# Gated block of long convolution, depthwise convolution and cross-attention for two sequences

A Trainium2 kernel in Tile, and a series of changes to it. Each change is traced through the code, then its result is given.

The first phase normalises and transposes each sequence into `xt`, then runs one TensorE projection per column listed in the entries of `seq` over four token blocks. Queued background closures compute keys and values, the depthwise convolution and the filter between projections, and results go to DRAM tiles such as `UU`, `QS` and `XF`. The second phase interleaves `stage_a` transform steps with 16 `attention` blocks, using the `woh` and `wol` tiles as scratch, and from the last two blocks on runs `stage_b`, which loads `w_out` into those same tiles after the last block. The third phase applies the inverse transform, the output projection as split high and low parts, the residual and the final norm. Slots of tagged pools and the framework's access tracking of SBUF, PSUM and DRAM tiles order the engines and queues.

## The inputs

The reference program's inputs, by name, type and shape:

~~~text
x_prompt: float32 [1, 2048, 1024]
x_sample: float32 [1, 2048, 1024]
mem_prompt: float32 [1, 256, 1024]
mem_sample: float32 [1, 256, 1024]
norm_g: float32 [1, 1024]
mem_norm_g: float32 [1, 1024]
w_in: float32 [1, 1024, 3328]
hy_short_w: float32 [1, 3, 1536]
hy_short_b: float32 [1, 1536]
hy_f_w1: float32 [1, 33, 64]
hy_f_b1: float32 [1, 64]
hy_f_fr1: float32 [1, 64]
hy_f_w2: float32 [1, 64, 64]
hy_f_b2: float32 [1, 64]
hy_f_fr2: float32 [1, 64]
hy_f_w3: float32 [1, 64, 64]
hy_f_b3: float32 [1, 64]
hy_f_fr3: float32 [1, 64]
hy_f_w4: float32 [1, 64, 1024]
hy_skip: float32 [1, 512]
cf_dw_w: float32 [1, 31, 256]
cf_dw_b: float32 [1, 256]
cf_ln_g: float32 [1, 256]
cf_ln_b: float32 [1, 256]
xa_w_kv: float32 [1, 1024, 512]
w_out: float32 [1, 1024, 1024]
final_g: float32 [1024]
~~~

## The kernel

This version passes the check below.

~~~python
import math
from collections import deque
from contextlib import ExitStack
import numpy as np
import concourse.bass as bass
import concourse.tile as tile
from concourse import mybir
from concourse._compat import with_exitstack
F32 = mybir.dt.float32
F32R = mybir.dt.float32r
BF16 = mybir.dt.bfloat16
AF = mybir.ActivationFunctionType
ALU = mybir.AluOpType
AX = mybir.AxisListType
P = 128
L = 2048
D = 1024
KC = D // P
NB = 4
TB = 512
EPS = 1e-6
CK = 31
CH = CK // 2
MAGIC = 12582912.0
C1, C2, C3 = 6.28125, 0.0019350051879882812, 3.0199159819e-07
PI_SAFE = 3.1415925
COL_X0, COL_X1, COL_V, COL_ZH = 0, 512, 1024, 1536
COL_CV, COL_CG, COL_ZC, COL_Q, COL_ZX = 2048, 2304, 2560, 2816, 3072
def _tables():
    f32 = np.float32
    n = np.arange(L, dtype=f32)
    t = (n / f32(L - 1)).astype(f32)
    step = (np.arange(16, dtype=f32) / f32(15)).astype(f32)
    bands = (f32(1e-4) * (f32(1) - step) + f32(15) * step).astype(f32)
    ang = ((f32(2.0 * math.pi / L) * bands)[None, :] * n[:, None]).astype(f32)
    z = np.concatenate([t[:, None], np.cos(ang), -np.sin(ang)], axis=1).astype(f32)
    lo, hi = math.log(1e-2) / 1.5, math.log(1e-2) / 0.3
    s = (np.arange(512, dtype=f32) / f32(511)).astype(f32)
    deltas = np.abs(f32(lo) * (f32(1) - s) + f32(hi) * s).astype(f32)
    n1 = np.arange(64)
    n2 = np.arange(64)
    m = 64 * n1[:, None] + n2[None, :]
    pos = np.where(m < L, m, (2 * L - m) % L)
    zt = np.zeros((66, 64, 32), f32)
    zt[:33] = z[pos[:32].T].transpose(2, 0, 1)
    zt[33:] = z[pos[32:].T].transpose(2, 0, 1)
    negt = -t[pos].reshape(64, 32, 2).transpose(2, 0, 1).reshape(128, 32)
    k1 = np.arange(64)
    phi = 2 * np.pi * ((m[:32, :, None] * k1[None, None, :]) % 4096) / 4096
    c, sn = np.cos(phi), np.sin(phi)
    t1 = np.zeros((2, 2, 32, 32, 2, 2, 64))
    for q in range(2):
        cq, sq = c[:, q::2], sn[:, q::2]
        t1[0, q, :, :, q, 0], t1[0, q, :, :, q, 1] = cq, -sq
        t1[1, q, :, :, q, 0], t1[1, q, :, :, q, 1] = sq, cq
    t4 = np.zeros((2, 64, 64, 2, 32))
    ct, st = c.transpose(2, 1, 0) / 4096, sn.transpose(2, 1, 0) / 4096
    t4[0, :, :, 0], t4[1, :, :, 0] = ct, -st
    t4[0, :, :, 1], t4[1, :, :, 1] = st, ct
    kk = np.arange(32)
    ph = 2 * np.pi * ((m[:, :, None] * kk[None, None, :]) % 4096) / 4096
    tf = np.zeros((2, 64, 32, 2, 2, 32))
    for q in range(2):
        tf[q, :, :, q, 0], tf[q, :, :, q, 1] = np.cos(ph)[:, q::2], -np.sin(ph)[:, q::2]
        tf[q, :, :, q, 1, 0] = ((-1.0) ** n1)[:, None]
    psi = 2 * np.pi * ((n2[:, None] * n2[None, :]) % 64) / 64
    cp, sp = np.cos(psi), np.sin(psi)
    def s2(cc, ss):
        return np.block([[cc, -ss], [ss, cc]])
    def s3(cc, ss):
        return np.block([[cc, ss], [-ss, cc]])
    cpr, spr = cp[:, ::-1], sp[:, ::-1]
    kz = s2(cp, sp)
    kz[64:] = 0
    th = 2 * np.pi * n2[:, None] / 128
    kh = np.zeros((128, 128))
    kh[64:, :64] = np.cos(th) * cp - np.sin(th) * sp
    kh[64:, 64:] = -np.cos(th) * sp - np.sin(th) * cp
    stab = np.stack([s2(cp, sp), s2(cpr, spr), s3(cp.T, sp.T), s3(cpr.T, spr.T), kz, kh], axis=1)
    out = {
        "zt": zt.reshape(66, L), "negt": negt, "delta": np.tile(deltas[None], (128, 1)),
        "t1": t1.reshape(128, 32, 256), "t4": t4.reshape(128, 64, 64), "tf": tf.reshape(128, 32, 128),
        "stab": stab, "ident": np.eye(128),
    }
    return {k: np.ascontiguousarray(v, dtype=f32) for k, v in out.items()}
@with_exitstack
def kernel_body(ctx: ExitStack, tc: tile.TileContext, a: dict):
    nc = tc.nc
    LEAD, BR, FR, PF = 8, 7, 1.0, 0
    NBT, F5, F2, ML = 6, 2, 3, 0
    PS = bass.MemoryType.PSUM
    xs = (a["x_prompt"], a["x_sample"])
    mems = (a["mem_prompt"], a["mem_sample"])
    outs = (a["y0"], a["y1"])
    dram = ctx.enter_context(tc.tile_pool(name="dram", bufs=1, space=bass.MemoryType.DRAM))
    HD = [[dram.tile([P, L + 2 * CH], F32, name=f"hd{g}{c}") for c in range(2)] for g in range(2)]
    SZ = [[dram.tile([P, L], F32, name=f"sz{g}{c}") for c in range(2)] for g in range(2)]
    QS = [[dram.tile([2, 64, 2, L], F32R, name=f"qs{g}{c}") for c in range(2)] for g in range(2)]
    ZX = [[dram.tile([P, L], F32, name=f"zx{g}{c}") for c in range(2)] for g in range(2)]
    KB = [dram.tile([P, 2048], F32R, name=f"kb{g}") for g in range(2)]
    VT = [dram.tile([P, 1536], F32R, name=f"vt{g}") for g in range(2)]
    YN = [[dram.tile([P, L], F32, name=f"yn{g}{c}") for c in range(2)] for g in range(2)]
    UU = dram.tile([32, 4, P, 2, 64], F32, name="uu")
    GG = dram.tile([32, 4, P, 2, 64], F32, name="gg")
    XF = dram.tile([64, 2, 33, 512], F32, name="xf")
    X1 = dram.tile([64, 2, 65, 512], F32, name="x1d")
    AA = dram.tile([64, 2, 65, 512], F32, name="aa")
    const = ctx.enter_context(tc.tile_pool(name="const", bufs=1))
    tiny = ctx.enter_context(tc.tile_pool(reuse_waits="tile", name="tiny", bufs=4))
    ident = const.tile([P, P], F32, name="ident")
    va = const.tile([P, 70], F32, name="va")
    vb = const.tile([P, 68], F32, name="vb")
    nc.gpsimd.dma_start(ident, a["ident"])
    nc.gpsimd.dma_start(va, a["va"])
    ones = const.tile([P, P], F32R, name="ones")
    one = const.tile([P, 1], F32, name="one")
    nc.gpsimd.memset(one, 1.0 / 256)
    nc.scalar.copy(ones, one.broadcast_to([P, P]))
    wf = const.tile([P, 384], F32, name="wf")
    dk = const.tile([P, TB + 32], F32, name="dk")
    eps = const.tile([P, 1], F32, name="eps")
    nc.gpsimd.memset(eps, EPS)
    mhalf = const.tile([P, 1], F32, name="mhalf")
    nc.gpsimd.memset(mhalf, -0.5)
    cnt = [0]
    def nm(s):
        cnt[0] += 1
        return f"{s}_{cnt[0]}"
    def psum(c, **tags):
        pools = {t: c.enter_context(tc.tile_pool(reuse_waits="tile", name=nm("ps" + t), bufs=b, space=PS)) for t, b in tags.items()}
        def mk(t):
            return lambda: pools[t].tile([P, TB], F32, tag=t, name=nm(t))
        return [mk(t) for t in tags]
    bgq, fq = deque(), deque()
    def bg(n, q=bgq):
        for _ in range(min(n, len(q))):
            q.popleft()()
    def split(hi, lo, src, sub_eng=None):
        nc.scalar.copy(hi, src)
        (sub_eng or nc.gpsimd).tensor_tensor(lo, src, hi.bitcast(F32), op=ALU.subtract)
    def rstd_of(src, junk):
        ss = tiny.tile([P, 1], F32, tag="ss", name=nm("ss"))
        nc.scalar.activation(junk, src, AF.Square, accum_out=ss)
        nc.vector.tensor_scalar(ss, ss, 1.0 / D, EPS, op0=ALU.mult, op1=ALU.add)
        nc.gpsimd.tensor_tensor(ss, ss, mhalf, op=ALU.pow)
        return ss
    with ExitStack() as c1:
        pj, tr, ms = psum(c1, pj=2, tr=2, ms=4)
        xtp = c1.enter_context(tc.tile_pool(reuse_waits="tile", name="xtp", bufs=4))
        bigp = c1.enter_context(tc.tile_pool(reuse_waits="tile", name="bigp", bufs=3))
        wp = c1.enter_context(tc.tile_pool(reuse_waits="tile", name="wp", bufs=8))
        smp = c1.enter_context(tc.tile_pool(reuse_waits="tile", name="smp", bufs=6))
        bgp = c1.enter_context(tc.tile_pool(reuse_waits="tile", name="bgp", bufs=2))
        def big(n=2048, dt=F32):
            return bigp.tile([P, n], dt, tag="big", name=nm("big"))
        def sm(n=TB, dt=F32):
            return smp.tile([P, n], dt, tag="sm", name=nm("sm"))
        def bt(n=TB, dt=F32):
            return bgp.tile([P, n], dt, tag="bg", name=nm("bg"), bufs=NBT)
        def ft(n=TB):
            return bgp.tile([P, n], F32, tag=f"f{n}", name=nm("f"), bufs=F5 if n == TB else F2)
        def cf_background(g):
            def start(st, b, c):
                hb = bt(TB + 2 * CH)
                nc.sync.dma_start(hb, HD[g][c][:, b * TB:b * TB + TB + 2 * CH])
                acc = bt()
                nc.gpsimd.tensor_scalar(acc, hb[:, 0:TB], vb[:, c:c + 1], vb[:, 62 + c:63 + c],
                                        op0=ALU.mult, op1=ALU.add)
                st["h", c], st["a", c] = hb, acc
            def tap(st, c, k):
                nc.vector.scalar_tensor_tensor(
                    st["a", c], st["h", c][:, k:k + TB], vb[:, 2 * k + c:2 * k + c + 1], st["a", c],
                    op0=ALU.mult, op1=ALU.add)
            def mean(src):
                mp = ms()
                for c in range(2):
                    hi, lo = bt(TB, F32R), bt(TB, F32R)
                    split(hi, lo, src[c])
                    nc.tensor.matmul(mp, ones, hi, start=c == 0, stop=False)
                    nc.tensor.matmul(mp, ones, lo, start=False, stop=c == 1)
                return mp
            def center(st):
                mp = mean([st["a", c] for c in range(2)])
                for c in range(2):
                    nc.vector.tensor_tensor(st["a", c], st["a", c], mp, op=ALU.subtract)
            def var(st):
                for c in range(2):
                    st["q", c] = st["h", c][:, 0:TB]
                    nc.scalar.activation(st["q", c], st["a", c], AF.Square)
                vp = mean([st["q", c] for c in range(2)])
                nc.scalar.activation(st["q", 0], vp, AF.Sqrt, bias=eps)
            def norm(st):
                nc.vector.reciprocal(st["q", 0], st["q", 0])
            def fin(st, c):
                acc = st["a", c]
                nc.gpsimd.tensor_tensor(acc, acc, st["q", 0], op=ALU.mult)
                nc.scalar.activation(acc, acc, AF.Silu, bias=vb[:, 66 + c:67 + c], scale=vb[:, 64 + c:65 + c])
            def outp(st, b, c):
                z = st["q", 1 - c]
                nc.sync.dma_start(z, SZ[g][c][:, b * TB:(b + 1) * TB])
                acc = st["a", c]
                nc.gpsimd.tensor_tensor(acc, acc, z, op=ALU.mult)
                nc.sync.dma_start(YN[g][c][:, b * TB:(b + 1) * TB], acc)
            for b in range(NB):
                st = {}
                for c in range(2):
                    bgq.append(lambda st=st, b=b, c=c: start(st, b, c))
                for k in range(1, CK):
                    for c in range(2):
                        bgq.append(lambda st=st, c=c, k=k: tap(st, c, k))
                for f in (center, var, norm):
                    bgq.append(lambda st=st, f=f: f(st))
                bgq.append(lambda st=st, b=b: (fin(st, 0), fin(st, 1)))
                bgq.append(lambda st=st, b=b: (outp(st, b, 0), outp(st, b, 1)))
        def filter_background():
            fb = big(2048, F32R)
            w4h, w4l, h2h, h2l = (fb[:, i * TB:(i + 1) * TB] for i in range(4))
            def start():
                raw = ft()
                nc.sync.dma_start(raw, a["wf"][:, 384:896])
                split(w4h, w4l, raw)
                nc.sync.dma_start(wf, a["wf"][:, 0:384])
                nc.sync.dma_start(dk[:, 0:TB], a["delta"])
                nc.sync.dma_start(dk[:, TB:TB + 32], a["negt"])
                for t in (h2h, h2l):
                    nc.scalar.activation(t, dk[:, 0:TB], AF.Copy, scale=0.0)
            fw = (wf[0:66, 0:128], wf[:, 128:256], wf[:, 256:384])
            W = 256
            def mlp(st, b, ly):
                if ly == 0:
                    st["h"] = ft(W)
                    nc.sync.dma_start(st["h"][0:66, :], a["zt"][:, b * W:(b + 1) * W])
                h, rows = st["h"], 66 if ly == 0 else P
                ps = ms()
                nc.tensor.matmul(ps[:, 0:W], fw[ly], h[0:rows, :], start=True, stop=True)
                y = ft(W)
                nc.vector.tensor_scalar(y, ps[:, 0:W], va[:, 64 + 2 * ly:65 + 2 * ly], va[:, 65 + 2 * ly:66 + 2 * ly],
                                        op0=ALU.add, op1=ALU.mult)
                k = h
                nc.gpsimd.tensor_scalar(k, y, 1.0 / (2 * math.pi), MAGIC, op0=ALU.mult, op1=ALU.add)
                nc.gpsimd.tensor_scalar(k, k, -MAGIC, 1.0, op0=ALU.add, op1=ALU.mult)
                for cst in (C1, C2, C3):
                    nc.vector.scalar_tensor_tensor(y, k, -cst, y, op0=ALU.mult, op1=ALU.add)
                nc.gpsimd.tensor_scalar(y, y, PI_SAFE, -PI_SAFE, op0=ALU.min, op1=ALU.max)
                if ly < 2:
                    nc.scalar.activation(y, y, AF.Sin)
                    st["h"] = y
                else:
                    nc.scalar.activation(y, y, AF.Sin)
                    for q in range(2):
                        r = slice(q * 64, (q + 1) * 64)
                        hv = [t.rearrange("p (n j) -> p n j", j=64)[r, :, q * 32:(q + 1) * 32] for t in (h2h, h2l)]
                        split(hv[0], hv[1], y[r, :].rearrange("p (n j) -> p n j", n=8))
            def taps(st, b, n):
                n2p = b * 4 + n
                if n % 2 == 0:
                    st["tf"] = ft(W)
                    nc.sync.dma_start(st["tf"], a["tf"][:, n2p:n2p + 2, :].rearrange("p n k -> p (n k)"))
                pw, hs = ms(), slice(n * P, (n + 1) * P)
                nc.tensor.matmul(pw, h2h[:, hs], w4h, start=True, stop=False)
                nc.tensor.matmul(pw, h2h[:, hs], w4l, start=False, stop=False)
                nc.tensor.matmul(pw, h2l[:, hs], w4h, start=False, stop=True)
                fl = ft()
                nc.scalar.activation(fl, dk[:, 0:TB], AF.Exp, scale=dk[:, TB + n2p:TB + n2p + 1])
                nc.vector.tensor_tensor(fl, pw, fl, op=ALU.mult)
                if n2p == 0:
                    sk = ft()
                    nc.sync.dma_start(sk[0:1, 0:TB], a["hy_skip"])
                    nc.gpsimd.memset(fl[32:33, :], 0.0)
                    nc.vector.tensor_tensor(fl[0:1, :], fl[0:1, :], sk[0:1, 0:TB], op=ALU.add)
                px = ms()
                nc.tensor.matmul(px, st["tf"][:, (n % 2) * P:(n % 2 + 1) * P], fl, start=True, stop=True)
                nc.scalar.copy(fl, px)
                nc.sync.dma_start(XF[2 * n2p:2 * n2p + 2, :, 0:32, :].rearrange("n r k c -> (n r) k c"), fl)
            fq.append(start)
            for b in range(8):
                st = {}
                for ly in range(3):
                    fq.append(lambda st=st, b=b, ly=ly: mlp(st, b, ly))
                for n in range(4):
                    fq.append(lambda st=st, b=b, n=n: taps(st, b, n))
        xt = {}
        def load_x(g, tb):
            xn = []
            for h in range(2):
                xb = big().rearrange("p (s d) -> p s d", s=2)
                r0 = tb * TB + h * 256
                for s in range(2):
                    nc.sync.dma_start(xb[:, s, :], xs[g][0, r0 + s * P:r0 + (s + 1) * P, :])
                    rs = rstd_of(xb[:, s, :], sm(1024, BF16))
                    nc.vector.tensor_scalar(xb[:, s, :], xb[:, s, :], rs, None, op0=ALU.mult)
                    xn.append(xb[:, s, :])
            return xn
        def build_xt(tb, xn):
            xh = xtp.tile([P, KC, TB], F32R, tag="xh", name=nm("xh"))
            xl = xtp.tile([P, KC, TB], F32R, tag="xl", name=nm("xl"))
            for h in range(2):
                hs = slice(h * 256, (h + 1) * 256)
                for k0 in range(0, KC, 2):
                    tp = tr() if k0 % 4 else ms()
                    for j in range(4):
                        k, i = k0 + j // 2, 2 * h + j % 2
                        nc.tensor.transpose(tp[:, j * P:(j + 1) * P], xn[i][:, k * P:(k + 1) * P], ident)
                    for j in range(2):
                        k, ps = k0 + j, tp[:, j * 256:(j + 1) * 256]
                        nc.scalar.activation(xh[:, k, hs], ps, AF.Copy, scale=va[:, k:k + 1])
                        nc.vector.scalar_tensor_tensor(xl[:, k, hs], ps, va[:, k:k + 1], xh[:, k, hs].bitcast(F32),
                                                       op0=ALU.mult, op1=ALU.subtract)
            xt[tb] = (xh, xl)
        def load_w(col, first=False):
            r = []
            for h in range(2):
                raw = sm()
                nc.sync.dma_start(raw, a["win"][col // P, :, h * 512:(h + 1) * 512])
                for q in range(2):
                    hi = wp.tile([P, 256], F32R, tag="whi", name=nm("whi"))
                    lo = wp.tile([P, 256], F32R, tag="wlo", name=nm("wlo"))
                    split(hi, lo, raw[:, q * 256:(q + 1) * 256], sub_eng=nc.vector if first and q else None)
                    r.append((hi, lo))
            return r
        def proj(w, tb):
            ps = pj()
            xh, xl = xt[tb]
            for k in range(KC):
                hi, lo = (t[:, (k % 2) * P:(k % 2 + 1) * P] for t in w[k // 2])
                nc.tensor.matmul(ps, hi, xh[:, k, :], start=k == 0, stop=False)
                nc.tensor.matmul(ps, hi, xl[:, k, :], start=False, stop=False)
                nc.tensor.matmul(ps, lo, xh[:, k, :], start=False, stop=k == KC - 1)
            return ps
        LAG = 64
        def hy_conv(st, ps, ch, tb, dst=None):
            pt = sm(578)
            if tb == 0:
                nc.gpsimd.memset(pt[:, 64:65], 0.0)
            else:
                nc.gpsimd.tensor_scalar(pt[:, 0:65], st["p"][:, 512:577], 1.0, 0.0, op0=ALU.mult, op1=ALU.add)
            nc.scalar.copy(pt[:, 65:577], ps)
            if tb == NB - 1:
                nc.gpsimd.memset(pt[:, 577:578], 0.0)
            st["p"] = pt
            o, e = (LAG if tb == 0 else 0), (512 + (LAG if tb == NB - 1 else 0))
            ct = sm(576)
            w = [va[:, 16 + 12 * k + ch:17 + 12 * k + ch] for k in range(3)]
            nc.gpsimd.tensor_scalar(ct[:, o:e], pt[:, o + 1:e + 1], w[1], va[:, 52 + ch:53 + ch],
                                    op0=ALU.mult, op1=ALU.add)
            nc.vector.scalar_tensor_tensor(ct[:, o:e], pt[:, o:e], w[0], ct[:, o:e], op0=ALU.mult, op1=ALU.add)
            out = rows(ct[:, o:e]) if dst is None else scatter(dst, tb * TB - LAG + o, e - o)
            nc.vector.scalar_tensor_tensor(out, rows(pt[:, o + 2:e + 2]), w[2], rows(ct[:, o:e]),
                                           op0=ALU.mult, op1=ALU.add)
            return out, o, e
        def scatter(pm, tok, n):
            return pm.rearrange("p (b a) -> p a b", a=32)[:, tok // 64:(tok + n) // 64, :]
        def rows(ap):
            return ap.rearrange("p (a b) -> p a b", b=64)
        def perm_out(pm, dst, ch, g):
            nc.sync.dma_start(dst[:, ch, :, g, :].rearrange("n c t -> c n t"), pm.rearrange("p (n t) -> p n t", t=64))
        def gate(u, tb, cv):
            out, o, e = cv
            v = scatter(u, tb * TB - LAG + o, e - o)
            nc.gpsimd.tensor_tensor(v, v, out, op=ALU.mult)
        def hy_u(g, i):
            st = {}
            def x1(tb, ps):
                if tb == 0:
                    st["u"] = big()
                hy_conv(st, ps, 4 + i, tb, st["u"])
            def v(tb, ps):
                gate(st["u"], tb, hy_conv(st, ps, 8 + i, tb))
                if tb == NB - 1:
                    perm_out(st["u"], UU, i, g)
            return [(COL_X1 + i * P, x1), (COL_V + i * P, v)]
        def hy_g(g, i):
            st = {}
            def z(tb, ps):
                if tb == 0:
                    st["u"] = big()
                nc.scalar.activation(scatter(st["u"], tb * TB, TB), rows(ps), AF.Silu)
            def x0(tb, ps):
                gate(st["u"], tb, hy_conv(st, ps, i, tb))
                if tb == NB - 1:
                    perm_out(st["u"], GG, i, g)
            return [(COL_ZH + i * P, z), (COL_X0 + i * P, x0)]
        def cf(g, i, small):
            st = {}
            def gt(tb, ps):
                if tb == 0:
                    zt = sm(CH)
                    nc.gpsimd.memset(zt, 0.0)
                    nc.sync.dma_start(HD[g][i][:, 0:CH], zt)
                    nc.sync.dma_start(HD[g][i][:, L + CH:L + 2 * CH], zt)
                    if not small:
                        st["s"] = big()
                st[tb] = sm() if small else st["s"][:, tb * TB:(tb + 1) * TB]
                nc.scalar.activation(st[tb], ps, AF.Sigmoid)
            def cv(tb, ps):
                nc.vector.tensor_tensor(st[tb], ps, st[tb], op=ALU.mult)
                if small:
                    nc.sync.dma_start(HD[g][i][:, CH + tb * TB:CH + (tb + 1) * TB], st[tb])
                elif tb % 2:
                    ds_ = slice((tb - 1) * TB, (tb + 1) * TB)
                    nc.sync.dma_start(HD[g][i][:, CH + (tb - 1) * TB:CH + (tb + 1) * TB], st["s"][:, ds_])
            return [(COL_CG + i * P, gt), (COL_CV + i * P, cv)]
        def silu_out(dst, col):
            def f(tb, ps):
                z = sm()
                nc.scalar.activation(z, ps, AF.Silu)
                nc.sync.dma_start(dst[:, tb * TB:(tb + 1) * TB], z)
            return (col, f)
        def xa_q(g, i):
            def f(tb, ps):
                qh, ql = sm(TB, F32R), sm(TB, F32R)
                nc.scalar.activation(qh, ps, AF.Copy, scale=0.125)
                nc.vector.scalar_tensor_tensor(ql, ps, 0.125, qh.bitcast(F32), op0=ALU.mult, op1=ALU.subtract)
                for j, q in enumerate((qh, ql)):
                    nc.sync.dma_start(QS[g][i][j, :, :, tb * TB:(tb + 1) * TB].rearrange("r h t -> h r t").bitcast(F32),
                                      q.bitcast(F32))
            return (COL_Q + i * P, f)
        def kv_background():
            st = {}
            def load():
                for g in range(2):
                    st["m", g] = big().rearrange("p (s d) -> p s d", s=2)
                    nc.sync.dma_start(st["m", g], mems[g][0].rearrange("(s p) d -> p s d", p=P))
            def norm():
                for g in range(2):
                    mb = st["m", g]
                    for s in range(2):
                        rs = rstd_of(mb[:, s, :], sm(1024, BF16))
                        nc.gpsimd.tensor_scalar(mb[:, s, :], mb[:, s, :], rs, 0.0, op0=ALU.mult, op1=ALU.add)
                    st["p", g] = ms(), ms()
            def fetch(k):
                raw, wh, wl = sm(), bt(TB, F32R), bt(TB, F32R)
                nc.sync.dma_start(raw, a["xa_w_kv"][0, k * P:(k + 1) * P, :])
                split(wh, wl, raw)
                st["w", k] = wh, wl
            def accum(k):
                wh, wl = st["w", k]
                gk = va[:, 8 + k:9 + k]
                for g in range(2):
                    mb, tp = st["m", g], tr()
                    for s in range(2):
                        nc.tensor.transpose(tp[:, s * P:(s + 1) * P], mb[:, s, k * P:(k + 1) * P], ident)
                    m = sm(TB, F32R)
                    mh, ml = m[:, 0:256], m[:, 256:512]
                    nc.scalar.activation(mh, tp[:, 0:256], AF.Copy, scale=gk)
                    nc.vector.scalar_tensor_tensor(ml, tp[:, 0:256], gk, mh.bitcast(F32),
                                                   op0=ALU.mult, op1=ALU.subtract)
                    for s, ps in enumerate(st["p", g]):
                        ss = slice(s * P, (s + 1) * P)
                        for j, (m_, w_) in enumerate(((mh, wh), (mh, wl), (ml, wh))):
                            nc.tensor.matmul(ps, m_[:, ss], w_, start=k == 0 and j == 0, stop=k == KC - 1 and j == 2)
            def store(g):
                kv = bt()
                vt = big(1536, F32R)
                vv = vt.rearrange("p (i j m x c) -> p i j m x c", i=2, j=2, m=2, x=3)
                nc.gpsimd.memset(vt.bitcast(F32), 0.0)
                for s, ps in enumerate(st["p", g]):
                    ss = slice(s * 256, (s + 1) * 256)
                    nc.scalar.copy(kv[:, ss], ps[:, 0:256])
                    split(vv[:, :, 0, s, 0:3:2, :], vv[:, :, 1, s, 0:3:2, :],
                          ps[:, 256:512].rearrange("p (i h c) -> p i h c", i=2, h=2), sub_eng=nc.vector)
                nc.sync.dma_start(VT[g].bitcast(F32), vt.bitcast(F32))
                pk = tr()
                for i in range(2):
                    for s in range(2):
                        nc.tensor.transpose(pk[:, i * 256 + s * P:i * 256 + (s + 1) * P],
                                            kv[:, s * 256 + i * P:s * 256 + (i + 1) * P], ident)
                kt = big(2048, F32R)
                kb = kt.rearrange("p (h q m) -> p h q m", h=4, q=2)
                for h in range(4):
                    r = slice(64 * (h % 2), 64 * (h % 2) + 64)
                    ro = slice(64 - 64 * (h % 2), 128 - 64 * (h % 2))
                    src = pk[r, (h // 2) * 256:(h // 2 + 1) * 256]
                    nc.scalar.copy(kb[r, h, 0, :], src)
                    nc.scalar.copy(kb[ro, h, 0, :], src)
                    nc.vector.tensor_tensor(kb[0:64, h, 1, :], src, kb[r, h, 0, :].bitcast(F32), op=ALU.subtract)
                    nc.gpsimd.memset(kb[64:128, h, 1, :].bitcast(F32), 0.0)
                nc.sync.dma_start(KB[g].bitcast(F32), kt.bitcast(F32))
            bgq.append(load)
            bgq.append(lambda: (norm(), fetch(0)))
            for k in range(KC):
                bgq.append(lambda k=k: (fetch(k + 1) if k < KC - 1 else None, accum(k)))
            for g in range(2):
                bgq.append(lambda g=g: store(g))
        def a_background(n0):
            st = {}
            def load():
                ut = big()
                st["u"] = ut[:, 0:1024].rearrange("p (n k t) -> p n k t", n=2, k=4)
                st["t"] = ut[:, 1024:1536]
                for i in range(2):
                    nc.sync.dma_start(st["u"][:, i], UU[n0 + i].rearrange("k c g t -> c k (g t)"))
                nc.sync.dma_start(st["t"].rearrange("p (n c) -> p n c", n=2), a["t1"][:, n0:n0 + 2, :])
                tt = big(1024, F32R)
                st["h"], st["l"] = tt[:, 0:512], tt[:, 512:1024]
                split(st["h"], st["l"], st["t"])
            def trans(i):
                tp = tr()
                for k in range(4):
                    nc.tensor.transpose(tp[:, k * P:(k + 1) * P], st["u"][:, i, k, :], ident)
                st["uh"], st["ul"] = bt(TB, F32R), bt(TB, F32R)
                split(st["uh"], st["ul"], tp, sub_eng=nc.vector)
            def mult(i, s):
                ss = slice(i * 256 + s * P, i * 256 + (s + 1) * P)
                px = ms()
                nc.tensor.matmul(px, st["h"][:, ss], st["uh"], start=True, stop=False)
                nc.tensor.matmul(px, st["l"][:, ss], st["uh"], start=False, stop=False)
                nc.tensor.matmul(px, st["h"][:, ss], st["ul"], start=False, stop=True)
                xo = sm()
                (nc.scalar.copy if s else nc.vector.tensor_copy)(xo, px)
                nc.sync.dma_start(X1[2 * (n0 + i) + s, :, 0:64, :], xo)
            bgq.append(load)
            for i in range(2):
                bgq.append(lambda i=i: trans(i))
                for s in range(2):
                    bgq.append(lambda i=i, s=s: mult(i, s))
        QUEUE = {(0, 0): [kv_background], (0, 4): [lambda: cf_background(0)], (1, 0): [filter_background],
                 (1, 4): [lambda: cf_background(1)],
                 (1, 22): [lambda n=n: a_background(n) for n in range(0, LEAD, 2)]}
        due = [0.0, 0.0]
        def background(rate, frate):
            for j, (r, q) in enumerate(((rate, bgq), (frate, fq))):
                due[j] += r
                bg(int(due[j]), q)
                due[j] -= int(due[j])
        seq = []
        for g in range(2):
            ch = [cf(g, 0, g == 0)] if g == 0 else [[c] for c in cf(g, 0, False)]
            ch += [[c] for c in cf(g, 1, False)]
            ch += [[silu_out(SZ[g][i], COL_ZC + i * P)] for i in range(2)]
            ch += [[c] for i in range(4) for c in hy_u(g, i)]
            ch += [[c] for i in range(4) for c in hy_g(g, i)]
            xa = [c for i in range(2) for c in (silu_out(ZX[g][i], COL_ZX + i * P), xa_q(g, i))]
            ch += [[xa[0]], [xa[1]], xa[2:4]] if g == 0 else [[c] for c in xa]
            seq += [(g, n, cs) for n, cs in enumerate(ch)]
        ready = {}
        def prefetch(idx):
            if idx < len(seq) and idx not in ready:
                ready[idx] = [load_w(col, idx == 0) for col, _ in seq[idx][2]]
        xn = load_x(0, 0)
        prefetch(0)
        n = 0
        for idx, (g, n_, cs) in enumerate(seq):
            if n_ == 0:
                n = 0
            if True:
                first, last = idx == 0, g == 0 and (idx + 1 == len(seq) or seq[idx + 1][0] == 1)
                prefetch(idx)
                ws = ready.pop(idx)
                if first:
                    nc.scalar.dma_start(vb, a["vb"])
                    build_xt(0, xn)
                    xn = load_x(0, 1)
                for tb in range(NB):
                    if first and tb > 0:
                        build_xt(tb, xn)
                        xn = load_x(0, tb + 1) if tb < NB - 1 else None
                    for w, (_, f) in zip(ws, cs):
                        f(tb, proj(w, tb))
                    if last:
                        build_xt(tb, xn)
                        xn = load_x(1, tb + 1) if tb < NB - 1 else None
                    else:
                        background(BR * len(cs), FR)
                    if tb == 2 and not last and g == 0 and idx + 2 < len(seq) and seq[idx + 2][0] == 1:
                        xn = load_x(1, 0)
                    if tb == PF:
                        prefetch(idx + 1)
                n += len(cs)
                for f in QUEUE.get((g, n - 1 if g else n - 2), ()):
                    f()
        bg(len(fq), fq)
        bg(len(bgq))
    wop = ctx.enter_context(tc.tile_pool(reuse_waits="tile", name="wop", bufs=1))
    wo = [[wop.tile([P, D], F32R, name=f"wo{j}{k}") for k in range(KC)] for j in range(2)]
    woh, wol = wo
    ynp = wop.tile([P, 4, 2, L], F32, name="ynp")
    with ExitStack() as c2:
        ms, tr, pa, po_ = psum(c2, ms=2, tr=3, pa=2, po=1)
        sp = c2.enter_context(tc.tile_pool(reuse_waits="tile", name="sp2", bufs=2))
        def tl_(tag, bufs, n=TB, dt=F32):
            return sp.tile([P, n], dt, tag=tag, name=nm(tag), bufs=bufs)
        def t_in():
            return tl_("in", 10)
        def t_out():
            return tl_("o", 5)
        kvs = {}
        def load_kv(g):
            kt, vt = ((woh[0:2], (woh[3], wol[4])), (wol[0:2], wol[2:4]))[g]
            for i in range(2):
                nc.gpsimd.dma_start(kt[i], KB[g][:, i * 1024:(i + 1) * 1024])
                nc.gpsimd.dma_start(vt[i][:, 0:768], VT[g][:, i * 768:(i + 1) * 768])
            kvs[g] = ([t.rearrange("p (h q m) -> p h q m", h=2, q=2) for t in kt],
                      [t[:, 0:768].rearrange("p (j m c) -> p j m c", j=2, m=2) for t in vt])
        qn = [0]
        def queries(g, i, tb):
            qt = (woh[2], wol[5])[qn[0] % 2]
            qn[0] += 1
            nc.gpsimd.dma_start(qt.rearrange("p (h t) -> p h t", h=2),
                                QS[g][i][:, :, :, tb * TB:(tb + 1) * TB].rearrange("q r h t -> (q r) h t"))
            return qt
        pn = [0]
        pts = ((wol[6], wol[7]), (woh[4], woh[5]), (woh[6], woh[7]), (wol[0], wol[1]), (wol[2], wol[3]))
        def attention(g, i, tb, qy):
            kb, vt = kvs[g]
            qt, en = qy, (8 * g + 4 * i + tb) // 4
            y = t_out()
            nc.sync.dma_start(y, ZX[g][i][:, tb * TB:(tb + 1) * TB])
            o = po_()
            for u in range(2):
                pth, ptl = (x.rearrange("p (k t) -> p k t", k=4) for x in pts[pn[0] % (5 if pn[0] < 10 else 3)])
                pn[0] += 1
                for t in range(2):
                    sc = ms()
                    for h in range(2):
                        q0 = h * TB + u * 256 + t * P
                        for j in range(2):
                            nc.tensor.matmul(sc[:, h * 256:(h + 1) * 256], qt[:, q0:q0 + P], kb[i][:, h, j, :],
                                             start=j == 0, stop=j == 1)
                    mx = tiny.tile([P, 2], F32, tag="mx", name=nm("mx"))
                    se = tiny.tile([P, 2], F32, tag="se", name=nm("se"))
                    nc.vector.tensor_reduce(mx, sc.rearrange("p (h m) -> p h m", h=2), axis=AX.X, op=ALU.max,
                                            negate=True)
                    e = ynp[:, en // 2, en % 2, (2 * u + t) * TB:(2 * u + t + 1) * TB]
                    for h in range(2):
                        nc.scalar.activation(e[:, h * 256:(h + 1) * 256], sc[:, h * 256:(h + 1) * 256], AF.Exp,
                                             bias=mx[:, h:h + 1], accum_out=se[:, h:h + 1])
                    nc.vector.reciprocal(se, se)
                    ev = e.rearrange("p (h m) -> p h m", h=2)
                    nc.gpsimd.tensor_tensor(ev, ev, se.unsqueeze(2).broadcast_to([P, 2, 256]), op=ALU.mult)
                    tp = tr()
                    for k in range(4):
                        nc.tensor.transpose(tp[:, k * P:(k + 1) * P], e[:, k * P:(k + 1) * P], ident)
                    tv = tp.rearrange("p (k t) -> p k t", k=4)
                    ts_ = slice(t * P, (t + 1) * P)
                    split(pth[:, :, ts_], ptl[:, :, ts_], tv, sub_eng=nc.vector)
                for n in range(12):
                    h, m, j = n // 6, n // 3 % 2, n % 3
                    nc.tensor.matmul(o[:, u * 256:(u + 1) * 256], vt[i][:, j // 2, m, 64 * h:64 * h + P],
                                     (pth, ptl, pth)[j][:, 2 * h + m, :], start=n == 0, stop=n == 11)
            nc.vector.tensor_tensor(ynp[:, 2 + i, g, tb * TB:(tb + 1) * TB], o, y, op=ALU.mult)
            if tb == NB - 1:
                nc.sync.dma_start(ynp[:, en // 2, en % 2, :], YN[en % 2][en // 2])
        def stage_a(n):
            u4 = t_in().rearrange("p (k t) -> p k t", k=4)
            (nc.gpsimd if n < LEAD + 2 else nc.sync).dma_start(u4, UU[n].rearrange("k c g t -> c k (g t)"))
            t1 = tl_("t1", 4, 256)
            (nc.gpsimd if n < LEAD + 2 else nc.sync).dma_start(t1, a["t1"][:, n, :])
            th, tl = tl_("th", 2, 256, F32R), tl_("tl", 2, 256, F32R)
            split(th, tl, t1)
            tp = tr()
            for k in range(4):
                nc.tensor.transpose(tp[:, k * P:(k + 1) * P], u4[:, k, :], ident)
            uh, ul = tl_("k0", 3, TB, F32R), tl_("k1", 3, TB, F32R)
            split(uh, ul, tp, sub_eng=nc.vector)
            for s in range(2):
                ss = slice(s * P, (s + 1) * P)
                px = pa()
                nc.tensor.matmul(px, th[:, ss], uh, start=True, stop=False)
                nc.tensor.matmul(px, tl[:, ss], uh, start=False, stop=False)
                nc.tensor.matmul(px, th[:, ss], ul, start=False, stop=True)
                xo = tl_("us", 4)
                (nc.scalar.copy if s else nc.vector.tensor_copy)(xo, px)
                nc.scalar.dma_start(X1[2 * n + s, :, 0:64, :], xo)
        def unit(x, t2, t3, kr, ki, op, out, e2):
            u = tr()
            nc.tensor.matmul(u, stab[:, t2, :], x, start=True, stop=True)
            us = tl_("us", 4)
            nc.scalar.copy(us[0:64, :], u[64:128, :])
            nc.scalar.copy(us[64:128, :], u[0:64, :])
            z = tl_("z", 4)
            nc.vector.tensor_tensor(z, u, kr, op=ALU.mult)
            e2.tensor_tensor(us, us, ki, op=ALU.mult)
            nc.gpsimd.tensor_tensor(z, z, us, op=op)
            o = pa()
            nc.tensor.matmul(o, stab[:, t3, :], z, start=True, stop=True)
            nc.scalar.copy(out, o)
        def spectrum(x, t):
            pk = ms()
            nc.tensor.matmul(pk, stab[:, t, :], x, start=True, stop=True)
            kr, ki = tl_("k0", 3), tl_("k1", 3)
            nc.vector.tensor_copy(kr[0:64, :], pk[0:64, :])
            nc.vector.tensor_copy(kr[64:128, :], pk[0:64, :])
            nc.scalar.activation(ki[0:64, :], pk[64:128, :], AF.Copy, scale=-1.0)
            nc.vector.tensor_copy(ki[64:128, :], pk[64:128, :])
            return kr, ki
        def rows2(d, k, n):
            return d[:, :, k:k + n, :].rearrange("n r k c -> r n (k c)")
        def wo_load(k):
            for h in range(2):
                raw, hs = t_in(), slice(h * TB, (h + 1) * TB)
                nc.sync.dma_start(raw, a["w_out"][0, k * P:(k + 1) * P, hs])
                split(woh[k][:, hs], wol[k][:, hs], raw)
        def fetch(d, k):
            x = t_in()
            nc.sync.dma_start(x, rows2(d, k, 1))
            return x
        blocks = [(g, i, tb) for g in range(2) for i in range(2) for tb in range(NB)]
        def more_b(k):
            nonlocal nb
            for _ in range(k):
                if nb < 33:
                    stage_b(nb)
                    nb += 1
        def more_a(k):
            nonlocal na
            for _ in range(k):
                if na < 32:
                    stage_a(na)
                    na += 1
        stab = sp.tile([P, 6, P], F32, name="stab", bufs=1)
        nc.sync.dma_start(stab, a["stab"])
        def stage_b(t):
            xf = fetch(XF, t % 32)
            kr, ki = spectrum(xf, 4 if t == 0 else (5 if t == 32 else 0))
            am = t_out()
            unit(fetch(X1, t), 0, 2, kr, ki, ALU.add, am, nc.vector)
            nc.scalar.dma_start(rows2(AA, t, 1), am)
            if 0 < t < 32:
                ar = t_out()
                unit(fetch(X1, 64 - t), 1, 3, kr, ki, ALU.subtract, ar, nc.gpsimd)
                nc.scalar.dma_start(rows2(AA, 64 - t, 1), ar)
            if t >= 9 and t % 3 == 0 and t < 32:
                k = t // 3 - 3
                wo_load(k)
        na, nb = LEAD, 0
        more_a(ML)
        load_kv(0)
        qy = queries(*blocks[0])
        for n in range(16):
            if n == 5:
                load_kv(1)
            more_a(1)
            nq = queries(*blocks[n + 1]) if n < 15 else None
            attention(*blocks[n], qy)
            more_a(1)
            if n >= 14:
                more_b(2)
            qy = nq
        more_b(33)
    with ExitStack() as c3:
        ms, tr = psum(c3, ms=5, tr=3)
        sp = c3.enter_context(tc.tile_pool(reuse_waits="tile", name="sp3", bufs=2))
        fg = sp.tile([P, D], F32, name="fg", bufs=1)
        nc.sync.dma_start(fg, a["final_g"].rearrange("(o d) -> o d", o=1).broadcast_to([P, D]))
        ynv = ynp.rearrange("p c g (n1 n2) -> p (c g) n2 n1", n2=64)
        def tokens(x, g, n):
            return x[0, :, :].rearrange("(n1 n2) d -> n2 n1 d", n2=64)[2 * n:2 * n + 2]
        for n in range(32):
            g4 = sp.tile([P, 4, P], F32, tag="g4", name=nm("g4"))
            nc.sync.dma_start(g4, GG[n].rearrange("k c g t -> c k (g t)"))
            t4 = sp.tile([P, 2, 64], F32, tag="t4", name=nm("t4"))
            nc.sync.dma_start(t4, a["t4"][:, 2 * n:2 * n + 2, :])
            at = sp.tile([P, 2, TB], F32, tag="at", name=nm("at"))
            for s in range(2):
                nc.sync.dma_start(at[:, s, :], AA[2 * n + s, :, 0:64, :])
            xr = sp.tile([P, D], F32, tag="xr", name=nm("xr"), bufs=3)
            for g in range(2):
                nc.sync.dma_start(xr[g * 64:(g + 1) * 64, :], tokens(xs[g], g, n))
            yc = tr().rearrange("p (k g s t) -> p k g s t", k=4, g=2, s=2)
            for k in range(4):
                for s in range(2):
                    nc.tensor.matmul(yc[:, k, :, s, :], at[:, s, k * P:(k + 1) * P], t4[:, s, :], start=True, stop=True)
            mf = sp.tile([P, TB], F32, tag="mf", name=nm("mf"))
            nc.vector.tensor_tensor(mf, yc.rearrange("p k g s t -> p (k g s t)"), g4.rearrange("p k t -> p (k t)"),
                                    op=ALU.mult)
            mh = sp.tile([P, 8, P], F32R, tag="mh", name=nm("mh"))
            ml = sp.tile([P, 8, P], F32R, tag="ml", name=nm("ml"))
            split(mh[:, 0:4, :].rearrange("p a b -> p (a b)"), ml[:, 0:4, :].rearrange("p a b -> p (a b)"), mf,
                  sub_eng=nc.vector)
            split(mh[:, 4:8, :].rearrange("p a (g s t) -> p (a g) s t", g=2, s=2),
                  ml[:, 4:8, :].rearrange("p a (g s t) -> p (a g) s t", g=2, s=2), ynv[:, :, 2 * n:2 * n + 2, :])
            for h in range(2):
                po = ms()
                hs = slice(h * 512, (h + 1) * 512)
                for i, k in enumerate((4, 5, 6, 7, 0, 1, 2, 3)):
                    nc.tensor.matmul(po, mh[:, k, :], woh[k][:, hs], start=i == 0, stop=False)
                    nc.tensor.matmul(po, mh[:, k, :], wol[k][:, hs], start=False, stop=False)
                    nc.tensor.matmul(po, ml[:, k, :], woh[k][:, hs], start=False, stop=i == 7)
                nc.vector.tensor_tensor(xr[:, hs], xr[:, hs], po, op=ALU.add)
            junk = sp.tile([P, D], BF16, tag="junk", name=nm("junk"))
            rs = rstd_of(xr, junk)
            nc.vector.scalar_tensor_tensor(xr, xr, rs, fg, op0=ALU.mult, op1=ALU.mult)
            for g in range(2):
                nc.scalar.dma_start(tokens(outs[g], g, n), xr[g * 64:(g + 1) * 64, :])
def _layout(a):
    def cols(v):
        return v.reshape(-1, P).T
    def twice(v):
        return np.concatenate([v.reshape(64, 1)] * 2, axis=0)
    va = [cols(a[k]) for k in ("norm_g", "mem_norm_g", "hy_short_w", "hy_short_b")]
    va += [twice(a[k]) for k in ("hy_f_b1", "hy_f_fr1", "hy_f_b2", "hy_f_fr2", "hy_f_b3", "hy_f_fr3")]
    vb = [cols(a[k]) for k in ("cf_dw_w", "cf_dw_b", "cf_ln_g", "cf_ln_b")]
    wf = np.zeros((P, 896), np.float32)
    for h in range(2):
        r = slice(h * 64, (h + 1) * 64)
        wf[33 * h:33 * (h + 1), h * 64:(h + 1) * 64] = a["hy_f_w1"][0]
        wf[r, 128 + h * 64:128 + (h + 1) * 64] = a["hy_f_w2"][0]
        wf[r, 256 + h * 64:256 + (h + 1) * 64] = a["hy_f_w3"][0]
        wf[r, 384:896] = a["hy_f_w4"][0][:, h * 512:(h + 1) * 512]
    win = a["w_in"][0].reshape(KC, P, -1, P).transpose(2, 1, 0, 3).reshape(-1, P, D)
    return {"va": np.concatenate(va, axis=1), "vb": np.concatenate(vb, axis=1), "wf": wf, "win": win}
_INS = ["x_prompt", "x_sample", "mem_prompt", "mem_sample", "hy_skip", "xa_w_kv", "w_out", "final_g"]
def kernel(**inputs):
    import concourse.bacc as _bacc
    from concourse.bass_utils import run_bass_kernel_spmd as _run
    nc = _bacc.Bacc("TRN2", target_bir_lowering=False, num_devices=1)
    arrays, aps = {}, {}
    for name, v in [(n, inputs[n]) for n in _INS] + list(_tables().items()) + list(_layout(inputs).items()):
        v = np.ascontiguousarray(v)
        arrays[f"in_{name}_dram"] = v
        aps[name] = nc.dram_tensor(f"in_{name}_dram", v.shape, mybir.dt.from_np(v.dtype), kind="ExternalInput").ap()
    for i in range(2):
        aps[f"y{i}"] = nc.dram_tensor(f"out_{i}_dram", (1, L, D), F32, kind="ExternalOutput").ap()
    with tile.TileContext(nc, schedule_with_timeline_sim=True) as tc:
        kernel_body(tc, aps)
    r = _run(nc, [arrays], core_ids=[0])
    return tuple(r.results[0][f"out_{i}_dram"] for i in range(2))
~~~

## The check

Each version is built for the chip and then run in the instruction-level simulator with its race detector on. The run must end, and the outputs must be finite and agree with the reference within bounds. A version can fail by a data race (a PSUM bank conflict among them), a semaphore race, a deadlock, NaN or inf, wrong values, a read of memory that it has not written, or a refusal by the build. The simulator fills memory that was never written with NaN and refuses most reads of bytes that still belong to an earlier tile. Tile gives a tile its slot at its first write; tiles of one tag take their slots in the order in which the code first writes them, while other ready work may be reordered; a deadlock over slots is found when the kernel is built.

## Change 1, to the kernel above

~~~diff
--- before.py
+++ after.py
@@ -87,7 +87,7 @@
 def kernel_body(ctx: ExitStack, tc: tile.TileContext, a: dict):
     nc = tc.nc
     LEAD, BR, FR, PF = 8, 7, 1.0, 0
-    NBT, F5, F2, ML = 6, 2, 3, 0
+    NBT, F5, F2, ML = 6, 2, 3, 2
     PS = bass.MemoryType.PSUM
     xs = (a["x_prompt"], a["x_sample"])
     mems = (a["mem_prompt"], a["mem_sample"])
@@ -562,7 +562,7 @@
                         xn = load_x(1, tb + 1) if tb < NB - 1 else None
                     else:
                         background(BR * len(cs), FR)
-                    if tb == 2 and not last and g == 0 and idx + 2 < len(seq) and seq[idx + 2][0] == 1:
+                    if tb == 2 and seq[idx][0] == 0 and idx + 2 < len(seq) and seq[idx + 2][0] == 1:
                         xn = load_x(1, 0)
                     if tb == PF:
                         prefetch(idx + 1)
~~~

The change sets `ML` to 2, so two `stage_a` calls precede `load_kv(0)`, and replaces the `not last` and `g == 0` tests on the `load_x(1, 0)` prefetch with `seq[idx][0] == 0`. Two things are to be checked: whether `more_a` still stages each remaining `n` exactly once, and whether every `build_xt(tb, xn)` receives the `xn` loaded for that group and `tb`.

`na` starts at `LEAD` = 8. `more_a(ML)` stages 8 and 9, and the 32 `more_a(1)` calls of the loop are guarded by `if na < 32`, so 10 to 31 follow once each and end in iteration n = 10. `more_b` starts at n = 14. The staging holds.

Group 0 has 1 + 2 + 2 + 8 + 8 + 3 = 24 entries in `seq`, idx 0 to 23. The new condition is true at idx 22, where idx + 2 is 24, and also at idx 23, where idx + 2 is 25. Idx 23 is the entry with `last` true.

There, at tb = 2, `build_xt(tb, xn)` runs, `xn = load_x(1, tb + 1)` loads block 3, and the next statement replaces it with `xn = load_x(1, 0)`. At tb = 3, `build_xt(tb, xn)` puts tokens 0 to 511 of `x_sample` into `xt[3]`. All 26 entries of group 1 project block 3 from it, so the second output is computed from wrong tokens. Group 0 has finished its projections of each block before it is rebuilt, so the first output still comes from the right tokens.

Verdict: it gives wrong values.

Result: the version gave wrong values.

~~~text
output 0 (1, 2048, 1024): relative error 2.727e-05 (under 2e-2 is asked for); farthest at (0, 1699, 619): -5.839324474334717 for -5.841793537139893
output 1 (1, 2048, 1024): relative error 7.489e-01 (under 2e-2 is asked for); farthest at (0, 1720, 546): 28.84827423095703 for -23.089120864868164
~~~

## Change 2, to the kernel above

~~~diff
--- before.py
+++ after.py
@@ -294,24 +294,19 @@
         def build_xt(tb, xn):
             xh = xtp.tile([P, KC, TB], F32R, tag="xh", name=nm("xh"))
             xl = xtp.tile([P, KC, TB], F32R, tag="xl", name=nm("xl"))
-            for h in range(2):
-                hs = slice(h * 256, (h + 1) * 256)
-                for k0 in range(0, KC, 2):
-                    tp = tr() if k0 % 4 else ms()
-                    for j in range(4):
-                        k, i = k0 + j // 2, 2 * h + j % 2
-                        nc.tensor.transpose(tp[:, j * P:(j + 1) * P], xn[i][:, k * P:(k + 1) * P], ident)
-                    for j in range(2):
-                        k, ps = k0 + j, tp[:, j * 256:(j + 1) * 256]
-                        nc.scalar.activation(xh[:, k, hs], ps, AF.Copy, scale=va[:, k:k + 1])
-                        nc.vector.scalar_tensor_tensor(xl[:, k, hs], ps, va[:, k:k + 1], xh[:, k, hs].bitcast(F32),
-                                                       op0=ALU.mult, op1=ALU.subtract)
+            for k in range(KC):
+                tp = tr() if k % 2 else ms()
+                for i in range(4):
+                    nc.tensor.transpose(tp[:, i * P:(i + 1) * P], xn[i][:, k * P:(k + 1) * P], ident)
+                nc.scalar.activation(xh[:, k, :], tp, AF.Copy, scale=va[:, k:k + 1])
+                nc.vector.scalar_tensor_tensor(xl[:, k, :], tp, va[:, k:k + 1], xh[:, k, :].bitcast(F32),
+                                               op0=ALU.mult, op1=ALU.subtract)
             xt[tb] = (xh, xl)
         def load_w(col, first=False):
             r = []
             for h in range(2):
                 raw = sm()
-                nc.sync.dma_start(raw, a["win"][col // P, :, h * 512:(h + 1) * 512])
+                (nc.scalar if first else nc.sync).dma_start(raw, a["win"][col // P, :, h * 512:(h + 1) * 512])
                 for q in range(2):
                     hi = wp.tile([P, 256], F32R, tag="whi", name=nm("whi"))
                     lo = wp.tile([P, 256], F32R, tag="wlo", name=nm("wlo"))
~~~

The change makes `build_xt` transpose all four token slices of one `k` into a full `tp` and evacuate it in one pass, and issues the first weight loads from the scalar queue. Two things are to be checked: whether the columns of `tp` land in `xh` and `xl` in the former token order, and whether the scalar-queue `raw` loads wait only on `sm` slots that earlier work frees.

`xn[i]` holds tokens 128·i to 128·i + 127 of the block. The former loop put slice i = 2h + j % 2 at column 256·h + 128·(j % 2) of `xh[:, k, :]`, which is column 128·i. The new loop transposes slice i into `tp[:, i * P:(i + 1) * P]` and copies all 512 columns, so the order is the same. A `tp` is 512 fp32 values, the 2 KiB bank of the Trainium skill's PSUM page. A build still uses four `ms` and four `tr` tiles, and a reused bank is freed by readers that stand earlier in the code, within a build by the activation and subtract of an earlier k. No background closure runs during idx 0 or in the `last` branch.

`sm` has 6 slots. `load_x(0, 0)` writes four junk tiles, then the two first columns take four `raw` tiles. Two of those find fresh slots, and the other two take slots freed by the first two Square activations. Those activations wait only for `xb` loads on the sync queue into unused `big` slots. The splits fill exactly the 8 `whi` and 8 `wlo` slots. Every wait of these loads and splits points to earlier code.

Verdict: it passes the check.

Result: the version passed the check.

## Change 3, to the kernel above

~~~diff
--- before.py
+++ after.py
@@ -600,7 +600,7 @@
                                 QS[g][i][:, :, :, tb * TB:(tb + 1) * TB].rearrange("q r h t -> (q r) h t"))
             return qt
         pn = [0]
-        pts = ((wol[6], wol[7]), (woh[4], woh[5]), (woh[6], woh[7]), (wol[0], wol[1]), (wol[2], wol[3]))
+        pts = ((wol[6], wol[7]), (woh[4], woh[5]), (woh[6], woh[7]))
         def attention(g, i, tb, qy):
             kb, vt = kvs[g]
             qt, en = qy, (8 * g + 4 * i + tb) // 4
@@ -608,7 +608,7 @@
             nc.sync.dma_start(y, ZX[g][i][:, tb * TB:(tb + 1) * TB])
             o = po_()
             for u in range(2):
-                pth, ptl = (x.rearrange("p (k t) -> p k t", k=4) for x in pts[pn[0] % (5 if pn[0] < 10 else 3)])
+                pth, ptl = (x.rearrange("p (k t) -> p k t", k=4) for x in pts[pn[0] % 3])
                 pn[0] += 1
                 for t in range(2):
                     sc = ms()
~~~

The change cuts `pts` from five scratch pairs to three, dropping `wol[0]` to `wol[3]`, and indexes it with `pn[0] % 3` throughout. Two things are to be checked: whether each rewrite of `pth` and `ptl` follows the matmuls that read that pair three uses earlier, and whether the three remaining pairs are disjoint from the tiles that `load_kv` and `queries` fill.

`attention` runs 16 times with two values of `u`, so `pn[0]` goes from 0 to 31, and uses p and p + 3 share a pair. Within one use, t = 0 and t = 1 write columns `ts_` of all four k, which covers the 1024 columns of `pth` and `ptl` before the 12 matmuls read them. The scalar copy and vector subtract of use p + 3 stand after those 12 matmuls in the code. Both touch the same `woh` or `wol` tiles, so access tracking makes the rewrite wait for the matmuls of use p. No pair is overwritten while it is still to be read.

The three pairs are `wol[6]`, `wol[7]` and `woh[4]` to `woh[7]`. `load_kv(0)` fills `woh[0]`, `woh[1]`, `woh[3]` and `wol[4]`. `load_kv(1)` fills `wol[0]` to `wol[3]`. `queries` alternates between `woh[2]` and `wol[5]`. These sets share no tile, so keys, values and queries keep their contents, and `wo_load` first writes at t = 9, after the last block.

Verdict: it passes the check.

Result: the version passed the check.

## Change 4, to the kernel above

~~~diff
--- before.py
+++ after.py
@@ -710,8 +710,10 @@
                     na += 1
         stab = sp.tile([P, 6, P], F32, name="stab", bufs=1)
         nc.sync.dma_start(stab, a["stab"])
+        x0f = sp.tile([P, TB], F32, name="x0f", bufs=1)
+        nc.sync.dma_start(x0f, rows2(XF, 0, 1))
         def stage_b(t):
-            xf = fetch(XF, t % 32)
+            xf = x0f if t in (0, 32) else fetch(XF, t)
             kr, ki = spectrum(xf, 4 if t == 0 else (5 if t == 32 else 0))
             am = t_out()
             unit(fetch(X1, t), 0, 2, kr, ki, ALU.add, am, nc.vector)
@@ -724,11 +726,10 @@
                 k = t // 3 - 3
                 wo_load(k)
         na, nb = LEAD, 0
-        more_a(ML)
         load_kv(0)
         qy = queries(*blocks[0])
         for n in range(16):
-            if n == 5:
+            if n == 4:
                 load_kv(1)
             more_a(1)
             nq = queries(*blocks[n + 1]) if n < 15 else None
~~~

The change loads `XF` row 0 once into `x0f` for `stage_b(0)` and `stage_b(32)`, drops the `more_a(ML)` call, and moves `load_kv(1)` from `n == 5` to `n == 4`. Two things are to be checked: whether `x0f` fits in SBUF and keeps its data until `stage_b(32)`, and whether `wol[0]` to `wol[3]` keep what `load_kv(1)` wrote until `attention` reads `kvs[1]`.

`x0f` takes 2048 bytes per partition. `sp2` grows from 70656 to 72704, and with 131072 for `wop` and about 5800 for `const` and `tiny` the sum is near 209600, under the about 208 KiB usable by the Trainium skill's SBUF page. The tile has its own tag and one writer, and t = 0 and t = 32 both used row 0 of `XF`, so its data stays valid. The dropped `more_a(ML)` had `ML` = 0.

`load_kv(1)` writes the group 1 keys to `wol[0]` and `wol[1]` and the values to `wol[2]` and `wol[3]`. It now runs at n = 4, ahead of `attention(*blocks[4], qy)`. That call has `pn[0]` = 8 and 9, both under 10, so the index is modulo 5: 8 % 5 = 3 picks `(wol[0], wol[1])` and 9 % 5 = 4 picks `(wol[2], wol[3])`. Its `split` calls wait for the loads and then overwrite all 1024 columns of the four tiles with transposed probabilities.

Nothing reloads them. From n = 8 the group 1 blocks read `kvs[1]` there as keys and values, so the second output is wrong.

Verdict: it gives wrong values.

Result: the version gave wrong values.

~~~text
output 0 (1, 2048, 1024): relative error 2.769e-05 (under 2e-2 is asked for); farthest at (0, 1920, 388): 10.425701141357422 for 10.42116641998291
output 1 (1, 2048, 1024): relative error 2.758e-01 (under 2e-2 is asked for); farthest at (0, 1602, 819): -13.973593711853027 for 1.7343560457229614
~~~

## Change 5, to the kernel above

~~~diff
--- before.py
+++ after.py
@@ -87,7 +87,7 @@
 def kernel_body(ctx: ExitStack, tc: tile.TileContext, a: dict):
     nc = tc.nc
     LEAD, BR, FR, PF = 8, 7, 1.0, 0
-    NBT, F5, F2, ML = 6, 2, 3, 0
+    NBT, F5, F2, ML = 6, 2, 3, 2
     PS = bass.MemoryType.PSUM
     xs = (a["x_prompt"], a["x_sample"])
     mems = (a["mem_prompt"], a["mem_sample"])
~~~

The change sets `ML` from 0 to 2, so `more_a(ML)` runs two `stage_a` calls before `load_kv(0)` and the first `queries`. Two things are to be checked: whether the gpsimd-queue loads of `u4` and `t1` in those calls wait only on data and slots that earlier work supplies, and whether every `X1` slice is written once before `stage_b` fetches it.

For n = 8 and 9 the test `n < LEAD + 2` is true, so both calls load `u4` and `t1` from the gpsimd queue. They take 2 of 10 `in` slots and 2 of 4 `t1` slots, all unused by `sp2` so far. The bytes under them were freed by first-phase pools, which closed earlier in the code. `UU` was completed by `hy_u(1, 3)` in the first phase, and `a["t1"]` is an input. The gpsimd subtract of each `split` needs only that call's `t1` and scalar copy, with two `th` and two `tl` slots for two calls. Nothing waits on `load_kv(0)`, which follows.

`a_background` covers n = 0 to 7, which is `X1` slices 0 to 15. `na` starts at 8, goes to 10 after `more_a(ML)`, and `if na < 32` lets 22 of the 32 later calls stage n = 10 to 31. Each call writes slices 2n and 2n + 1, so slices 16 to 63 are written once. The last call falls in iteration n = 10, `more_b(2)` first runs at n = 14, and the tracked accesses to `X1` order each fetch after the stores.

Verdict: it passes the check.

Result: the version passed the check.
